# A change to a kernel

A Trainium2 kernel in raw Bass. Each change is traced through the code before it is run; then its result is given, and at the end why.

## The inputs

From the reference program:

~~~python
D_MODEL = 1024
BATCH = 1
SEQ = 512
DEPTH = 1
HG_HEADS = 4
HG_DK = 128
HG_DV = 128
HG_K = HG_HEADS * HG_DK
HG_V = HG_HEADS * HG_DV
HG_CHUNK = 64
NSA_HEADS = 8
NSA_KV = 2
NSA_DH = 64
NSA_HPG = NSA_HEADS // NSA_KV
NSA_Q = NSA_HEADS * NSA_DH
NSA_KVW = NSA_KV * NSA_DH
CMP_BLOCK = 32
CMP_STRIDE = 16
CMP_HID = 128
SEL_BLOCK = 64
SEL_TOPK = 8
WINDOW = 512
Q_BLOCK = 128
FORCE_BONUS = 1000.0
REL_BUCKETS = 32
REL_MAX_DIST = 1024
D_FF = 4 * D_MODEL
EPS = 1e-6
NEG_BIG = -1e30
_SPLITS = (HG_K, HG_K, HG_V, HG_V, NSA_Q, NSA_KVW, NSA_KVW, NSA_KVW, NSA_KVW, NSA_KVW, NSA_KVW, 3 * NSA_HEADS, D_MODEL, D_MODEL)
IN_COLS = sum(_SPLITS)
kernel_name = "hybrid_hgrn2_nsa_block"
_drawn_inputs = setup_inputs
def setup_inputs(seed: int = 0) -> dict:
    key = jax.random.key(seed)
    ks = jax.random.split(key, 17)
    f32 = jnp.float32
    def nrm(k, shape, scale):
        return jax.random.normal(k, shape, f32) * scale
    def gain(k, shape):
        return 1.0 + 0.02 * jax.random.normal(k, shape, f32)
    return {
        "x": nrm(ks[0], (BATCH, SEQ, D_MODEL), 1.0),
        "rel_bias": nrm(ks[1], (REL_BUCKETS, NSA_HEADS), 0.5),
        "hg_lb_logits": nrm(ks[2], (DEPTH, HG_K), 0.5),
        "norm_mix": gain(ks[3], (DEPTH, D_MODEL)),
        "w_in": nrm(ks[4], (DEPTH, D_MODEL, IN_COLS), D_MODEL ** -0.5),
        "hg_out_gain": gain(ks[5], (DEPTH, HG_DV)),
        "nsa_qk_gain": gain(ks[6], (DEPTH, 4, NSA_DH)),
        "cmp_pos": nrm(ks[7], (DEPTH, 2, CMP_BLOCK, NSA_DH), 0.02),
        "cmp_w1": nrm(ks[8], (DEPTH, 2, CMP_BLOCK * NSA_DH, CMP_HID), (CMP_BLOCK * NSA_DH) ** -0.5),
        "cmp_b1": nrm(ks[9], (DEPTH, 2, CMP_HID), 0.01),
        "cmp_w2": nrm(ks[10], (DEPTH, 2, CMP_HID, NSA_DH), CMP_HID ** -0.5),
        "w_branch_a": nrm(ks[11], (DEPTH, HG_V, D_MODEL), HG_V ** -0.5),
        "w_branch_b": nrm(ks[12], (DEPTH, NSA_Q, D_MODEL), NSA_Q ** -0.5),
        "w_out": nrm(ks[13], (DEPTH, D_MODEL, D_MODEL), D_MODEL ** -0.5),
        "norm_mlp": gain(ks[14], (DEPTH, D_MODEL)),
        "w_up": nrm(ks[15], (DEPTH, D_MODEL, D_FF), D_MODEL ** -0.5),
        "w_down": nrm(ks[16], (DEPTH, D_FF, D_MODEL), 0.5 * D_FF ** -0.5),
    }
def setup_inputs(seed=0):
    import zlib
    import numpy as np
    out = dict(_drawn_inputs(seed))
    spreads = {}
    factors = {'norm_mix': 3.583,
     'hg_out_gain': 7.643,
     'nsa_qk_gain': 8.0,
     'cmp_pos': 35.0,
     'cmp_b1': 57.837,
     'norm_mlp': 15.783,
     'rel_bias': 5.58}
    for name, (base, spread) in spreads.items():
        noise = np.random.default_rng([zlib.crc32(name.encode()), seed]).standard_normal(out[name].shape)
        drawn = base * np.exp(spread * noise) if base else spread * noise
        out[name] = jnp.asarray(drawn.astype(out[name].dtype))
    for name, factor in factors.items():
        out[name] = (out[name] * factor).astype(out[name].dtype)
    return out
~~~

## The kernel

This version passes the check below. Parts that the changes do not touch are left out, as marked.

~~~python
from contextlib import ExitStack
import numpy as np
import concourse.bass as bass
from concourse import mybir
F32 = mybir.dt.float32
F32R = mybir.dt.float32r
U8 = mybir.dt.uint8
ACT = mybir.ActivationFunctionType
ALU = mybir.AluOpType
AX_X = mybir.AxisListType.X
P = 128
D = 1024
S = 512
KT = D // P
ST = S // P
HG = 4
NH = 8
DH = 64
# ... lines 19 to 24 left out
NSPLIT = 2
# ... lines 26 to 28 left out
TW = 640
CHUNKS = [f"{a}{h}" for h in range(HG) for a in "fq"] + [f"i{c}" for c in range(4)]
CHUNKS += ["kc", "vc", "ks", "kw", "nq0", "nq1", "nq2", "nq3", "m0", "m1", "m2"]
# ... lines 32 to 34 left out
N_STRAIGHT = len(CHUNKS)
HALVES = 2
UP_T = FF // P // HALVES
N_CHUNKS = N_STRAIGHT + HALVES * (UP_T + KT * UP_T // KT)
AT = {name: n for n, name in enumerate(CHUNKS)}
# ... lines 40 to 46 stand in the diff
MCOLS = 280
FOLD_KB = 206
NM = [3, 3, 2]
def build_block(nc, xT, w, oh, masks, ident_in, small_in, w2, rel, scratch, skewed, out):
    with ExitStack() as ctx:
        base = (nc.sbuf_base + 31) // 32 * 32
        def at(name, kb, shape, dt=F32):
            return nc.alloc_sbuf_tensor_at(name, shape, dt, offset=base + int(kb * 1024))
        def sem(name):
            return ctx.enter_context(nc.semaphore(name))
        ones = at("ones", 0, [P, P])
# ... lines 58 to 61 left out
        small = at("small", 3.75, [P, 128])
        g_mix, g_mlp = small[:, 0:8], small[:, 8:16]
        g_hg, g_q, g_kc, g_ks, g_kw, b1_k, b1_v = (small[:, n:n + 1] for n in range(16, 23))
        pos_k, pos_v = small[:, 23:39], small[:, 39:55]
        eps = small[:, 64:65]
        hhi = at("hhi", 4.5, [P, KT, S], F32R)
        hlo = at("hlo", 20.5, [P, KT, S], F32R)
# ... lines 69 to 77 stand in the diff
        f = at("f", 92.5, [P, HG, S])
        e = at("e", 100.5, [P, HG, S])
        tot = at("tot", 100.5, [P, HG * S])
        sc = at("sc", 108.5, [P, HG, 10, P])
        near = at("near", 156.5, [P, 16, 32])
        v_i = at("v_i", 128.5, [P, ST, S])
        gs = at("gs", 136.5, [P, HG, S])
        oahi = at("oahi", 144.5, [P, HG, S], F32R)
        oalo = at("oalo", 152.5, [P, HG, S], F32R)
# ... lines 87 to 91 left out
        rstd = at("rstd", 184.5, [P, 2, S])
# ... lines 93 to 98 left out
        bias = at("bias", 100.5, [P, NH, S])
# ... lines 100 to 104 left out
        vc = at("vc", 176.5, [P, 2, DH])
# ... lines 106 to 118 left out
        mins = small[:, 80:88].rearrange("p (r g) -> p r g", r=4)
        mc, sumc, okc = (cst[:, n:n + 8] for n in (136, 144, 160))
        wcs = [cst[:, 152:160], small[:, 96:104]]
        w2_k, w2_v = cst[:, 168:296], cst[:, 296:360]
        relx = at("relx", 198.5, [33, NH])
        ohs = at("ohs", 199.5, [33, TW])
        line = at("line", 202.5, [NH, TW - 128])
        line2 = at("line2", 198.75, [NH, 128])
# ... lines 127 to 131 left out
        bank = [ctx.enter_context(nc.psum_tensor(f"bank{n}", [P, 512], F32)) for n in range(8)]
        w_landed = [sem(f"w_landed{n}") for n in range(NRAW)]
        w_split = sem("w_split")
        w_open = sem("w_open")
# ... lines 136 to 142 stand in the diff
        bias_in = sem("bias_in")
        x_again = sem("x_again")
        set_up = sem("set_up")
        lines_copied = sem("lines_copied")
        y_read = sem("y_read")
        gs_raw = sem("gs_raw")
        free = [sem("bank0_read"), sem("bank1_read")]
        stat_in = sem("stat_in")
        stat_out = sem("stat_out")
        rs_ready = sem("rs_ready")
        rs_used = sem("rs_used")
# ... lines 154 to 159 stand in the diff
        decayed = sem("decayed")
        sc_done = sem("sc_done")
        near_placed = sem("near_placed")
        raw_placed, xf_clear = sem("raw_placed"), sem("xf_clear")
# ... lines 164 to 186 left out
        mix_f, mix_hi, mix_lo = sem("mix_f"), sem("mix_hi"), sem("mix_lo")
        x2_ready, x2_sq, sq_sum = sem("x2_ready"), sem("x2_sq"), sem("sq_sum")
        relu_d, u_t, u_f, u_hi, u_lo = (sem(n) for n in ("relu_d", "u_t", "u_f", "u_hi", "u_lo"))
        y_ready, y_out = sem("y_ready"), sem("y_out")
# ... lines 191 to 197 stand in the diff
        users += ["ga4", "ga5", "ga6", "ga7"] + [f"gb{n}" for n in range(KT)] + [f"wo{n}" for n in range(KT)]
        USE = {name: n for n, name in enumerate(users)}
        U0 = len(users)
        def bank_of(name):
            return bank[USE[name] % 2]
        block = ctx.enter_context(nc.Block())
        @block.sync
# ... lines 205 to 215 stand in the diff
            with sp.Fori(0, (N_CHUNKS - FIRST) // 4) as i:
                for j in range(4):
                    sp.wait_ge(w_split, 4 * i + (FIRST + j - NRAW + 1))
                    load(4 * i + (FIRST + j), (FIRST + j) % NRAW)
        @block.gpsimd
        def _(pool):
            def split(c, raw, two):
                pool.tensor_scalar(whi[:, two, :], wraw[:, raw, :], 1.0, 0.0, ALU.mult, ALU.add).then_inc(w_hi, 1)
                pool.wait_ge(w_hi, c + 1)
                pool.tensor_tensor(wlo[:, two, :], wraw[:, raw, :], whi[:, two, :].bitcast(F32),
                                   ALU.subtract).then_inc(w_split, 1)
            def split_straight(c):
                pool.wait_ge(w_landed[c % NRAW], 16 * (c // NRAW + 1))
                if c >= NSPLIT:
                    pool.wait_ge(w_used, c - NSPLIT + 1)
# ... lines 231 to 238 stand in the diff
            def scale(t):
                gi, qb = divmod(t, 4)
                i, b = divmod(gi, 2)
                n = (qb + 1) * P
                pool.wait_ge(w_ready, t + 1)
                for g in range(2):
                    p_ = p_ring[:, t % 3, g, 0:n]
                    c = 3 * (4 * g + i) + 1 + b
                    pool.tensor_scalar(p_, p_, rinv[:, t % 4, g:g + 1], gate3[:, qb, c:c + 1], ALU.mult, ALU.mult
                                       ).then_inc(p_scaled[g], 1)
            for t in range(NT):
                if t in GB_AFTER:
                    split_straight(AT[GB_AFTER[t]] + 1)
                scale(t)
            for c in range(AT["gb7"] + 2, POOL_FIRST):
                split_straight(c)
            with pool.Fori(0, (N_CHUNKS - POOL_FIRST) // 4) as i:
                for j in range(4):
                    c = POOL_FIRST + j
                    pool.wait_ge(w_landed[c % NRAW], 16 * i + 16 * (c // NRAW + 1))
                    pool.wait_ge(w_used, 4 * i + (c - NSPLIT + 1))
                    pool.sem_inc(w_open, 1)
                    split(4 * i + c, c % NRAW, c % NSPLIT)
        @block.tensor
        def _(pe):
            def take(name):
                c = AT[name]
                pe.wait_ge(w_split, c + 1)
                return whi[:, c % NSPLIT, :], wlo[:, c % NSPLIT, :]
            def claim(name):
                n = USE[name]
                if n >= 2:
                    pe.wait_ge(free[n % 2], n // 2)
                return bank[n % 2]
# ... lines 273 to 276 left out
            def project(name, hi=None, lo=None, each_k=None):
                hi = hhi if hi is None else hi
                lo = hlo if lo is None else lo
                wh, wl = take(name)
                to = claim(name)
                for k in range(KT):
                    if each_k is not None:
                        each_k(k)
                    c = slice(k * P, k * P + P)
# ... lines 286 to 305 stand in the diff
                for name, nk in zip(names, tiles):
                    wh, wl = take(name)
                    for kk in range(nk):
                        c = slice(kk * cols, kk * cols + cols)
                        for t in range(ST):
                            to = bank[2 + t][:, 0:cols]
                            hh, hl = hhi[:, k, t * P:t * P + P], hlo[:, k, t * P:t * P + P]
                            pe.matmul(to, hh, wh[:, c], start=k == 0, stop=False)
                            pe.matmul(to, hh, wl[:, c], start=False, stop=False)
                            last = pe.matmul(to, hl, wh[:, c], start=False, stop=k == KT - 1)
                        k += 1
                    last.then_inc(w_used, 1)
                    yield
            pe.wait_ge(lines_copied, 2)
# ... lines 320 to 328 left out
            def own(pair):
                to = None
                for h in (2 * pair, 2 * pair + 1):
                    pe.wait_ge(kq_ready, h + 1)
                    to = sc_bank() if to is None else to
                    for t in range(ST):
                        c = h % 2 * P + 32 * t
                        for j in range(4):
                            at_ = slice(t * P + 32 * j, t * P + 32 * j + 32)
                            last = pe.matmul(to[32 * j:32 * j + 32, c:c + 32], k_dec[:, h, at_], q_raw[:, h, at_],
# ... lines 339 to 341 left out
            def near_level(n):
                m = LEVELS[n]
                pe.wait_ge(decayed, n + 1)
                to = sc_bank()
# ... lines 346 to 356 left out
            def level_32():
                pe.wait_ge(decayed, 6)
                to = sc_bank()
# ... lines 360 to 368 left out
            def level_64():
                pe.wait_ge(decayed, 7)
                for pair in range(2):
                    to = sc_bank()
# ... lines 373 to 378 left out
            def level_128():
                pe.wait_ge(decayed, 8)
                for pair in range(2):
                    to = sc_bank()
# ... lines 383 to 388 left out
            def level_256(hs):
                pe.wait_ge(decayed, 9)
                for h in hs:
                    to = sc_bank()
# ... lines 393 to 427 left out
            def hidden(j, half):
# ... lines 429 to 436 left out
                last.then_inc(w_used, 1)
            def fold_hidden(j):
                pe.wait_ge(set_up, 4)
# ... lines 440 to 454 left out
            to = claim("cmp_k")
            pe.matmul(to[:, 0:64], w2_k, gel[0], start=True, stop=True).then_inc(cmp_out, 1)
# ... lines 457 to 462 left out
            def mixed_values(h):
                to = bank[2 + h]
# ... lines 465 to 480 left out
            to = claim("cmp_v")
# ... lines 482 to 573 left out
            pe.wait_ge(oa_lo, HG)
# ... lines 575 to 577 left out
            for n in range(KT):
                wh, wl = take(f"ab{n}")
                for j, (hi, lo) in enumerate(((oahi, oalo), (obhi, oblo))):
# ... lines 581 to 584 left out
                    to = bank[2 + (2 * n + j) % 4]
# ... lines 586 to 588 left out
                last.then_inc(w_used, 1)
# ... lines 590 to 593 left out
            def up_tile(c, r, i):
                slot, b = c % NSPLIT, r % 2
                pe.wait_ge(w_split, 4 * i + (c + 1))
                pe.wait_ge(free[b], 2 * i + r // 2)
# ... lines 598 to 603 left out
                last.then_inc(w_used, 1)
            for half in range(HALVES):
# ... lines 606 to 608 left out
                for j in range(peeled):
                    up_tile(c0 + j, r0 + j, 0)
                    if j == 0:
                        pe.wait_ge(stat_in, 13)
                        pe.matmul(bank[2][:], ones[:], tmp[:], start=True, stop=True).then_inc(stat_out, 1)
# ... lines 614 to 618 left out
                with pe.Fori(0, KT // 2) as i:
                    for j in range(2):
                        b = (r0 + j) % 2
                        pe.wait_ge(free[b], i + (r0 + j) // 2)
                        for part in range(2):
                            slot = (c0 + 2 * j + part) % NSPLIT
# ... lines 625 to 627 left out
                                if j == 0:
                                    pe.wait_ge(u_lo, half * UP_T + kk + 1)
                                c = slice(k * P, k * P + P)
                                last = three(bank[b][:], whi[:, slot, c], wlo[:, slot, c], uhi[:, kk, :],
                                             ulo[:, kk, :], kk == 0, kk == 15)
# ... lines 633 to 639 stand in the diff
            steps = [0]
            def link(ins):
                steps[0] += 1
                ins.then_inc(act_step, 1)
# ... lines 644 to 676 stand in the diff
                act.sem_inc(free[USE[f"f{h}"] % 2], 1)
                act.sem_inc(f_exp, 1)
                act.wait_ge(w_used, AT[f"q{h}"] + 1)
                link(act.activation(q_raw[:, h, :], bank_of(f"q{h}")[:], ACT.Copy))
                act.sem_inc(free[USE[f"q{h}"] % 2], 1)
                act.sem_inc(q_copied, 1)
            act.wait_ge(line_out, 32)
            act.dma_start(skewed, bass.AP(tensor=scratch.tensor, offset=P - 1, ap=[[TW, NH], [-1, P], [1, S]])
                          ).then_inc(skew_out, 16)
            act.wait_ge(w_used, AT["i3"] + 1)
            for t in range(ST):
                act.activation(v_i[:, t, :], bank[2 + t][:], ACT.Copy).then_inc(tok_copied, 1)
            squares = [0]
            def raw_and_square(name, raw):
                act.wait_ge(w_used, AT[name] + 1)
                act.activation(raw, bank_of(name)[:], ACT.Copy).then_inc(raw_copied, 1)
                if squares[0] >= 2:
                    act.wait_ge(stat_out, squares[0])
                link(act.activation(sq[:, squares[0] % 2, :], bank_of(name)[:], ACT.Square))
                act.sem_inc(free[USE[name] % 2], 1)
                act.sem_inc(stat_in, 1)
                squares[0] += 1
            def blocks(j):
                name = ("kc", "vc")[j]
                act.wait_ge(xf_clear, 1)
                act.wait_ge(w_used, AT[name] + 1)
                raw = bank_of(name)
                for par in range(2):
                    for g in range(2):
                        v = raw[64 * g:64 * g + 64, :].rearrange("p (n b two) -> p b n two", b=8, two=2)
                        for a in range(2):
                            last = act.activation(xf[j][64 * par:64 * par + 64, 8 * a:8 * a + 8, g, 0:NCMP],
                                                  v[:, :, a:a + NCMP, par], ACT.Copy)
                last.then_inc(raw_placed, 1)
                act.wait_ge(raw_placed, j + 1)
                act.sem_inc(free[USE[name] % 2], 1)
# ... lines 713 to 739 left out
            for n in range(2):
                act.wait_ge(sc_done, SC_128 + n + 1)
                act.activation(sc[:, 2 * n:2 * n + 2, 4:6, :].rearrange("p h b t -> p h (b t)"),
                               bank[6 + n][:].rearrange("p (h t) -> p h t", h=2), ACT.Copy).then_inc(sc_kept[n], 1)
            act.wait_ge(w_used, AT["m2"] + 1)
            for t in range(ST):
                act.activation(v_sw[:, t, :], bank[2 + t][:, 0:256], ACT.Copy)
                act.activation(gate3[:, t, :], bank[2 + t][:, 256:MCOLS], ACT.Exp, scale=-1.0).then_inc(tok_copied, 1)
            def gelu_exp(j):
                act.wait_ge(csum, j + 1)
                act.activation(hid[:, 3 * j + 2, :], hid[:, 3 * j + 1, :], ACT.Exp,
                               scale=-2.0 * 0.7978845608028654).then_inc(cexp, 1)
            def copy_hidden(j):
                act.wait_ge(w_used, AT[f"c{j}1"] + 1)
                if j:
                    act.wait_ge(folded, j)
                act.activation(hraw[:], bank[4 + j][:, 0:256], ACT.Copy).then_inc(hraw_ready, 1)
            def copy_g(h):
                name = f"g{h}"
                act.wait_ge(w_used, AT[name] + 1)
                link(act.activation(gs[:, h, :], bank_of(name)[:], ACT.Copy))
                act.sem_inc(free[USE[name] % 2], 1)
            def copy_256(h):
                act.wait_ge(sc_done, SC_128 + 2 + h + 1)
                act.activation(sc[:, h, 6:10, :].rearrange("p b t -> p (b t)"), bank[6 + h % 2][:],
                               ACT.Copy).then_inc(sc_kept[h % 2], 1)
            def copy_gate(name):
                act.wait_ge(w_used, AT[name] + 1)
                act.activation(gates[:, "ab".index(name[1]), int(name[2]), :], bank_of(name)[:], ACT.Copy
                               ).then_inc(free[USE[name] % 2], 1)
# ... lines 770 to 781 left out
            act.sem_inc(free[USE["cmp_k"] % 2], 1)
            act.sem_inc(stat_in, 1)
# ... lines 784 to 786 left out
            def square_o(h):
                act.wait_ge(o_done, h + 1)
                act.wait_ge(stat_out, 7 if h < 2 else 7 + h)
                act.activation(sq[:, h % 2, :], bank[2 + h][:], ACT.Square).then_inc(stat_in, 1)
# ... lines 791 to 796 left out
            for h in range(HG):
# ... lines 798 to 802 left out
                act.activation(oahi[:, h, :], o_ring[:, h % 2, :], ACT.Copy).then_inc(oa_hi, 1)
                if h == 0:
                    act.wait_ge(skew_out, 16)
                    act.dma_start(bias[:], skewed.rearrange("h p u -> p h u")).then_inc(bias_in, 16)
            copy_gate("ga4")
            for qb in range(ST):
# ... lines 809 to 811 left out
                act.activation(pcv, pcv, ACT.Exp, scale=-1.0).then_inc(cp_ready, 1)
                copy_gate(("ga5", "ga6", "ga7", "gb0")[qb])
                act.wait_ge(cpT_done, qb + 1)
                act.activation(pcT[:, :, qb * P:qb * P + P], bank[4][:, 0:256].rearrange("p (g t) -> p g t", g=2),
                               ACT.Copy).then_inc(cpT_copied, 1)
            copy_gate("gb1")
            def evacuate(t):
# ... lines 819 to 822 left out
                to = (pt_low, pt_high)[qb // 2][gi % 2]
                c = qb % 2 * P
                act.activation(to[:, 0, 0:qb + 1, c:c + P], bank[4][:, 0:(qb + 1) * P].rearrange("p (k q) -> p k q", q=P),
                               ACT.Copy).then_inc(pt_ready[0], 1)
            def out_high(i):
                for g in range(2):
                    act.wait_ge(pv_done[g], 4 * i + 4)
                act.activation(obhi[:, i, :], bank[6 + i % 2][:], ACT.Copy).then_inc(ob_hi, 1)
# ... lines 831 to 846 left out
            for name in ("gb6", "gb7"):
                act.wait_ge(free[USE[name] % 2], USE[name] // 2 + 1)
# ... lines 849 to 852 left out
            for n in range(KT):
                act.wait_ge(mix_f, n + 1)
                act.activation(hhi[:, n, :], rstd[:, n % 2, :], ACT.Copy).then_inc(mix_hi, 1)
            for n in range(KT):
                act.wait_ge(x2_ready, n + 1)
                act.activation(ghi[:, n, :], x2[:, n, :], ACT.Copy, scale=g_mlp[:, n:n + 1]).then_inc(h_hi, 1)
                if n >= 2:
                    act.wait_ge(sq_sum, n - 1)
                act.activation(sq[:, n % 2, :], x2[:, n, :], ACT.Square).then_inc(x2_sq, 1)
            outs[0] += 1
            act.wait_ge(stat_out, outs[0])
            link(act.activation(rstd[:, 0, :], bank[2][:], ACT.Ln, scale=1.0 / D, bias=eps))
            act.activation(rstd[:, 0, :], rstd[:, 0, :], ACT.Exp, scale=-1.0).then_inc(rs_ready, 1)
            for half in range(HALVES):
# ... lines 867 to 869 left out
                with act.Fori(0, UP_T // 4) as i:
                    for j in range(4):
                        b, s = (r0 + j) % 2, j % 2
                        act.wait_ge(w_used, 4 * i + (c0 + j + 1))
                        act.activation(r_ring[:, s, :], bank[b][:], ACT.Relu).then_inc(relu_d, 1)
                        act.wait_ge(u_f, 4 * i + (t0 + j + 1))
                        act.activation(uhi[:, 4 * i + j, :], u_ring[:, s, :], ACT.Copy).then_inc(u_hi, 1)
# ... lines 877 to 881 left out
        def _(dve):
            steps = [0]
            def link(ins):
                steps[0] += 1
                ins.then_inc(dve_step, 1)
                dve.wait_ge(dve_step, steps[0])
            def leave(ins, name):
                ins.then_inc(free[USE[name] % 2], 1)
            dve.memset(ones[:], 1.0).then_inc(set_up, 1)
            link(dve.memset(pair_ones[:], 0.0))
            dve.memset(pair_ones[0:64, 0:64], 1.0)
            dve.memset(eps, EPS)
# ... lines 894 to 917 stand in the diff
            link(dve.tensor_scalar(g_q, g_q, -(DH ** -0.5), None, ALU.mult))
# ... lines 919 to 925 stand in the diff
            for h in range(HG):
                dve.wait_ge(f_exp, h + 1)
                link(dve.tensor_scalar(f[:, h, :], e[:, h, :], BIG, 1.0, ALU.min, ALU.add))
                link(dve.reciprocal(f[:, h, :], f[:, h, :]))
                link(dve.scalar_tensor_tensor(k_dec[:, h, :], e[:, h, :], BIG, f[:, h, :], ALU.min, ALU.mult))
                dve.wait_ge(q_copied, h + 1)
                dve.tensor_tensor(q_dec[:, h, :], q_raw[:, h, :], f[:, h, :], ALU.mult).then_inc(kq_ready, 1)
            dve.wait_ge(kq_ready, HG)
            dve.sem_inc(decayed, 1)
            flat = near[:].rearrange("p x c -> p (x c)")
# ... lines 936 to 941 left out
            for m in LEVELS[1:]:
                tot_at[m] = (o_, HG * S // m)
                o_ += HG * S // m
# ... lines 945 to 948 left out
            def advance(n):
                m = LEVELS[n]
                nb = HG * S // (2 * m)
# ... lines 952 to 954 left out
                dve.tensor_tensor(totals(2 * m).rearrange("p (n one) -> p n one", one=1), t[:, :, 0:1], t[:, :, 1:2],
                                  ALU.mult)
                dve.tensor_tensor(kv[:, :, 0, :], kv[:, :, 0, :], t[:, :, 1:2].broadcast_to([P, nb, m]), ALU.mult)
                link(dve.tensor_tensor(qv[:, :, 1, :], qv[:, :, 1, :], t[:, :, 0:1].broadcast_to([P, nb, m]),
                                       ALU.mult))
                dve.sem_inc(decayed, 1)
            def keep_near(n):
                m = LEVELS[n]
                to = flat.rearrange("p (n two m) -> p n two m", two=2, m=m)
                dve.copy_predicated(to[:, :, 1, :], mask[:, n * 256:n * 256 + 256].rearrange("p (n m) -> p n m", m=m),
                                    bank[6 + n % 2][:, 0:256].rearrange("p (n m) -> p n m", m=m)
                                    ).then_inc(sc_kept[n % 2], 1)
            def keep_32():
                for j in (0, 2):
                    rows, c = slice(32 * j, 32 * j + 32), slice(32 * j + 32, 32 * j + 64)
                    last = dve.tensor_copy(sc[rows, :, 0:4, c],
                                           bank[7][rows, :].rearrange("p (h t c) -> p h t c", h=HG, t=4))
# ... lines 972 to 978 left out
            def norm(raw, gain):
                n = normed_n[0]
                dve.wait_ge(rs_ready, n + 2)
                dve.wait_ge(raw_copied, n + 1)
                link(dve.scalar_tensor_tensor(raw, raw, gain, rstd[:, (n + 1) % 2, :], ALU.mult, ALU.mult))
                dve.sem_inc(rs_used, 1)
                dve.sem_inc(normed, 1)
                normed_n[0] += 1
            def leave_stat(name):
                dve.sem_inc(free[USE[name] % 2], 1)
# ... lines 989 to 993 left out
                                             pos_.rearrange("p (n one) -> p n one", one=1).broadcast_to([P, 16, NCMP]),
                                             ALU.add)
                last.then_inc(xc_f, 1)
            def blocks_low(j):
# ... lines 998 to 1003 stand in the diff
            positions(0)
            keep_own(1)
            positions(1)
            blocks_low(0)
            blocks_low(1)
            for n in range(7):
# ... lines 1010 to 1017 left out
                if n >= 1:
                    name, raw, gain = (("st_ks", ksn[:], g_ks), ("st_kw", kwn[:], g_kw), ("st_q0", qn[:, 0, :], g_q),
                                       ("st_q1", qn[:, 1, :], g_q), ("st_q2", qn[:, 2, :], g_q),
# ... lines 1021 to 1028 left out
            for j in range(2):
# ... lines 1030 to 1032 left out
                link(dve.tensor_tensor(t_, u_, u_, ALU.mult))
                link(dve.tensor_scalar(t_, t_, 0.044715, 1.0, ALU.mult, ALU.add))
                link(dve.tensor_tensor(t_, t_, u_, ALU.mult))
                link(dve.tensor_scalar(t_, t_, -50.0, None, ALU.max))
                dve.sem_inc(csum, 1)
# ... lines 1038 to 1040 left out
                dve.tensor_tensor(gel[j], u_, e_, ALU.mult).then_inc(gel_ready, 1)
            dve.wait_ge(rs_ready, 8)
# ... lines 1043 to 1049 left out
            dve.sem_inc(rs_used, 1)
            dve.sem_inc(kcn_ready, 1)
# ... lines 1052 to 1055 left out
            dve.sem_inc(vc_ready, 1)
            leave_stat("cmp_v")
            def oa_low(h):
                dve.wait_ge(oa_hi, h + 1)
                dve.tensor_tensor(oalo[:, h, :], o_ring[:, h % 2, :], oahi[:, h, :].bitcast(F32),
                                  ALU.subtract).then_inc(oa_lo, 1)
            for h in range(HG):
                dve.wait_ge(rs_ready, 9 + h)
# ... lines 1064 to 1068 left out
                dve.sem_inc(rs_used, 1)
                dve.sem_inc(o_free, 1)
                dve.tensor_tensor(o_, o_, gs[:, h, :], ALU.mult).then_inc(oa_f, 1)
# ... lines 1072 to 1077 left out
            def c_shift(qb):
# ... lines 1079 to 1094 left out
                dve.sem_inc(cs_shift, 1)
                dve.tensor_scalar(okc, mc, BIG / 10, None, ALU.is_lt)
            def c_weight(qb):
# ... lines 1098 to 1106 left out
                dve.tensor_tensor(pcv, pcv, by_head(wc).broadcast_to([P, NH, nc_]), ALU.mult).then_inc(cp_scaled, 1)
# ... lines 1108 to 1110 left out
            def shift(t, g):
# ... lines 1112 to 1116 left out
                dve.tensor_tensor_reduce(
                    out=p_ring[:, t % 3, g, 0:n], in0=bank[2 + g][:, 0:n], in1=bias[:, 4 * g + gi // 2, S - n:S],
                    scale=1.0, scalar=3.0e38, op0=ALU.add, op1=ALU.min, accum_out=mins[:, t % 4, g:g + 1]
# ... lines 1120 to 1123 left out
            def evacuate(t):
# ... lines 1125 to 1128 left out
                to = (pt_low, pt_high)[qb // 2][gi % 2]
# ... lines 1130 to 1132 left out
            def out_low(i):
                dve.wait_ge(ob_hi, i + 1)
                dve.tensor_tensor(oblo[:, i, :], bank[6 + i % 2][:], obhi[:, i, :].bitcast(F32),
                                  ALU.subtract).then_inc(ob_lo, 1)
# ... lines 1137 to 1147 left out
            def mix_low(n):
                dve.wait_ge(mix_hi, n + 1)
                dve.tensor_tensor(hlo[:, n, :], rstd[:, n % 2, :], hhi[:, n, :].bitcast(F32),
                                  ALU.subtract).then_inc(mix_lo, 1)
            for n in range(KT):
                dve.wait_ge(gate_sig, 2 if n < 4 else 4)
                dve.wait_ge(w_used, AT[f"ab{n}"] + 1)
                if n >= 2:
                    dve.wait_ge(mix_lo, n - 1)
                for j in range(2):
                    dve.tensor_tensor(gates[:, j, n, :], gates[:, j, n, :], bank[2 + (2 * n + j) % 4][:],
                                      ALU.mult).then_inc(y_read, 1)
                dve.wait_ge(y_read, 2 * n + 2)
                dve.tensor_tensor(rstd[:, n % 2, :], gates[:, 0, n, :], gates[:, 1, n, :], ALU.add).then_inc(mix_f, 1)
# ... lines 1162 to 1165 left out
            def g_low(n):
                dve.wait_ge(h_hi, KT + n + 1)
                dve.scalar_tensor_tensor(glo[:, n, :], x2[:, n, :], g_mlp[:, n:n + 1], ghi[:, n, :].bitcast(F32),
                                         ALU.mult, ALU.subtract).then_inc(g_lo, 1)
            for n in range(KT):
                dve.wait_ge(w_used, AT[f"wo{n}"] + 1)
                link(dve.tensor_tensor(x2[:, n, :], x2[:, n, :], bank_of(f"wo{n}")[:], ALU.add))
                dve.sem_inc(x2_ready, 1)
                leave_stat(f"wo{n}")
                g_low(n)
                dve.wait_ge(x2_sq, 4 + n + 1)
# ... lines 1177 to 1180 left out
                dve.sem_inc(sq_sum, 1)
            dve.sem_inc(stat_in, 1)
            dve.wait_ge(rs_ready, 13)
            for half in range(HALVES):
# ... lines 1185 to 1187 left out
                with dve.Fori(0, UP_T // 4) as i:
                    for j in range(4):
                        b, s = (r0 + j) % 2, j % 2
                        dve.wait_ge(relu_d, 4 * i + (t0 + j + 1))
                        dve.tensor_tensor(t_ring[:, s, :], bank[b][:], rstd[:, 0, :], ALU.mult).then_inc(u_t, 1)
                        dve.wait_ge(u_t, 4 * i + (t0 + j + 1))
                        dve.tensor_tensor(u_ring[:, s, :], t_ring[:, s, :], r_ring[:, s, :], ALU.mult).then_inc(u_f, 1)
                        dve.wait_ge(u_hi, 4 * i + (t0 + j + 1))
                        dve.sem_inc(free[b], 1)
                        dve.tensor_tensor(ulo[:, 4 * i + j, :], u_ring[:, s, :], uhi[:, 4 * i + j, :].bitcast(F32),
                                          ALU.subtract).then_inc(u_lo, 1)
                c0 += UP_T
                r0 += UP_T
                with dve.Fori(0, KT // 2) as i:
                    for j in range(2):
                        b = (r0 + j) % 2
                        dve.wait_ge(w_used, 4 * i + (c0 + 2 * j + 2))
                        if half == 0:
                            dve.tensor_tensor(x2[:, 2 * i + j, :], x2[:, 2 * i + j, :], bank[b][:], ALU.add
                                              ).then_inc(free[b], 1)
                        else:
# ... lines 1209 to 1211 left out
                            dve.sem_inc(free[b], 1)
def make_oh():
# ... lines 1214 to 1218 left out
    oh = np.zeros((33, TW), np.float32)
# ... lines 1220 to 1229 left out
def lay_out(inputs):
# ... lines 1231 to 1233 left out
    hq, hf_, hi, hg, nq, kc, vc, ks, vs, kw, vw, ng, ga, gb = (
# ... lines 1235 to 1266 left out
    at = N_STRAIGHT
# ... lines 1268 to 1307 left out
~~~

## The check

Each version is built for the chip and then run in the instruction-level simulator with its race detector on. The run must end, and the outputs must be finite and agree with the reference within bounds. A version can fail by a data race, a semaphore race, a deadlock, NaN or inf, wrong values, a read of memory that it has not written, or a refusal by the build. The simulator fills memory that was never written with NaN and refuses most reads of bytes that still belong to an earlier tile.

## Change 1, to the kernel above

~~~diff
--- before.py
+++ after.py
@@ -40,7 +40,7 @@
 FIRST = N_CHUNKS % 4 + 4
 POOL_FIRST = N_CHUNKS % 4 + 48
 SMALL = 55
-N_CONSTS = 6
+N_CONSTS = 5
 NT = 32
 LAG = 2
 GB_AFTER = {1: "gb2", 6: "gb3", 12: "gb4", 18: "gb5", 24: "gb6", 31: "gb7"}
@@ -69,9 +69,11 @@
         wraw = at("wraw", 36.5, [P, NRAW, CW])
         wsp = at("wsp", 52.5, [P, 2, NSPLIT, CW], F32R)
         whi, wlo = wsp[:, 0], wsp[:, 1]
-        x0 = at("x0", 68.5, [P, KT, S])
-        xsq = at("xsq", 84.5, [P, KT, S])
-        hf = at("hf", 100.5, [P, 4, S])
+        xsq = at("xsq", 68.5, [P, KT, S])
+        x0 = at("x0", 84.5, [P, KT, S])
+        xhi = at("xhi", 128.5, [P, KT, S], F32R)
+        xlo = at("xlo", 144.5, [P, KT, S], F32R)
+        hf = at("hf", 160.5, [P, 4, S])
         q_raw = at("q_raw", 68.5, [P, HG, S])
         q_dec = at("q_dec", 76.5, [P, HG, S])
         k_dec = at("k_dec", 84.5, [P, HG, S])
@@ -136,7 +138,7 @@
         w_hi = sem("w_hi")
         w_used = sem("w_used")
         x_in = [sem(f"x_in{n}") for n in range(4)]
-        consts_in = sem("consts_in")
+        consts_in, small_landed = sem("consts_in"), sem("small_landed")
         bias_line = sem("bias_line")
         line_out = sem("line_out")
         skew_out = sem("skew_out")
@@ -154,6 +156,8 @@
         act_step = sem("act_step")
         dve_step = sem("dve_step")
         hf_ready, h_hi = sem("hf_ready"), sem("h_hi")
+        x_hi, x_lo = sem("x_hi"), sem("x_lo")
+        first_out = sem("first_out")
         lo_ready = [sem("lo_even"), sem("lo_odd")]
         g_lo = sem("g_lo")
         f_exp, q_copied, kq_ready = sem("f_exp"), sem("q_copied"), sem("kq_ready")
@@ -191,7 +195,7 @@
         users = []
         for h in range(HG):
             users += [f"f{h}", f"q{h}"]
-        users = ["stat_x"] + users + ["kc", "vc", "ks", "kw", "st_ks", "nq0", "st_kw", "nq1", "st_q0", "nq2", "st_q1",
+        users = users + ["kc", "vc", "ks", "kw", "st_ks", "nq0", "st_kw", "nq1", "st_q0", "nq2", "st_q1",
                  "nq3", "st_q2", "st_q3", "g0", "g1", "g2", "cmp_k", "g3", "st_kc", "ga0", "st_o0", "cmp_v"]
         for h in range(1, HG):
             users += [f"ga{h}", f"st_o{h}"]
@@ -205,11 +209,10 @@
         def _(sp):
             def load(c, slot):
                 sp.dma_start(wraw[:, slot, :], w[c]).then_inc(w_landed[slot], 16)
+            load(0, 0)
             for n in range(4):
                 sp.dma_start(x0[:, 2 * n:2 * n + 2, :], xT[:, 2 * n:2 * n + 2, :]).then_inc(x_in[n], 16)
-                if n >= 2:
-                    load(n - 2, n - 2)
-            for c in range(2, FIRST):
+            for c in range(1, FIRST):
                 if c >= NRAW:
                     sp.wait_ge(w_split, c - NRAW + 1)
                 load(c, c % NRAW)
@@ -231,8 +234,8 @@
                 split(c, c % NRAW, c % NSPLIT)
             for c in range(AT["gb2"] + 1):
                 split_straight(c)
-                if c == NSPLIT - 1:
-                    for k in range(1, KT, 2):
+                if c in (2, 3):
+                    for k in (4 * c - 7, 4 * c - 5):
                         pool.wait_ge(h_hi, k + 1)
                         pool.tensor_tensor(hlo[:, k, :], hf[:, k % 4, :], hhi[:, k, :].bitcast(F32),
                                            ALU.subtract).then_inc(lo_ready[1], 1)
@@ -286,20 +289,28 @@
                     last = three(to[:], wh[:, c], wl[:, c], hi[:, k, :], lo[:, k, :], k == 0, k == KT - 1)
                 last.then_inc(w_used, 1)
             stats = [0]
-            def stat(name, matrix, squares, n=S):
+            def stat(name, matrix, squares, n=S, to=None):
                 stats[0] += 1
                 pe.wait_ge(stat_in, stats[0])
-                to = claim(name)
+                to = claim(name) if to is None else to
                 pe.matmul(to[:, 0:n], matrix, squares, start=True, stop=True).then_inc(stat_out, 1)
-            pe.wait_ge(set_up, 3)
-            stat("stat_x", ones[:], xsq[:, 0, :])
+            def x_split(k):
+                pe.wait_ge(x_lo, k + 1)
+            def x_stat(k):
+                if k == 5:
+                    pe.wait_ge(set_up, 3)
+                    stat("stat_x", ones[:], xsq[:, 0, :], to=bank[2])
+            project("f0", xhi, xlo, x_split)
+            project("q0", xhi, xlo, x_stat)
             pe.wait_ge(consts_in, 16 * N_CONSTS)
-            pe.matmul(bank[2][0:NH, 0:512], relx[:], ohs[:, 0:512], start=True, stop=True).then_inc(bias_line, 1)
-            pe.matmul(bank[3][0:NH, 0:P], relx[:], ohs[:, 512:TW], start=True, stop=True).then_inc(bias_line, 1)
+            pe.matmul(bank[3][0:NH, 0:512], relx[:], ohs[:, 0:512], start=True, stop=True).then_inc(bias_line, 1)
+            pe.matmul(bank[4][0:NH, 0:P], relx[:], ohs[:, 512:TW], start=True, stop=True).then_inc(bias_line, 1)
+            project("f1", xhi, xlo)
+            project("q1", xhi, xlo)
             def h_split(k):
                 pe.wait_ge(lo_ready[k % 2], k // 2 + 1)
-            for h in range(HG):
-                project(f"f{h}", each_k=h_split if h == 0 else None)
+            for h in range(2, HG):
+                project(f"f{h}", each_k=h_split if h == 2 else None)
                 project(f"q{h}")
             def token_major(names, tiles, cols):
                 k = 0
@@ -633,7 +644,8 @@
                             last.then_inc(w_used, 1)
         @block.scalar
         def _(act):
-            for dst, src in ((small[:, 0:SMALL], small_in), (relx[0:32, :], rel), (ohs[:], oh),
+            act.dma_start(small[:, 0:SMALL], small_in).then_inc(small_landed, 16)
+            for dst, src in ((relx[0:32, :], rel), (ohs[:], oh),
                              (ident[:], ident_in), (cst[:, 168:360], w2), (mask_f[:], masks)):
                 act.dma_start(dst, src).then_inc(consts_in, 16)
             act.preload_act_table_set("natural_log_exp_and_others")
@@ -644,33 +656,44 @@
                 act.wait_ge(act_step, steps[0])
             rs = [0]
             outs = [0]
-            def inverse_rms(name, dim, n=S):
+            def inverse_rms(name, dim, n=S, source=None):
                 outs[0] += 1
                 act.wait_ge(stat_out, outs[0])
                 to = rstd[:, rs[0] % 2, 0:n]
                 if rs[0] >= 2:
                     act.wait_ge(rs_used, rs[0] - 1)
-                link(act.activation(to, bank_of(name)[:, 0:n], ACT.Ln, scale=1.0 / dim, bias=eps))
+                source = bank_of(name) if source is None else source
+                link(act.activation(to, source[:, 0:n], ACT.Ln, scale=1.0 / dim, bias=eps))
                 act.activation(to, to, ACT.Exp, scale=-0.5).then_inc(rs_ready, 1)
                 rs[0] += 1
                 return to
+            def x_square(n):
+                act.activation(xsq[:, 2 * n:2 * n + 2, :], x0[:, 2 * n:2 * n + 2, :], ACT.Square).then_inc(x2_sq, 1)
+            act.wait_ge(small_landed, 16)
             for n in range(4):
                 act.wait_ge(x_in[n], 16)
-                act.activation(xsq[:, 2 * n:2 * n + 2, :], x0[:, 2 * n:2 * n + 2, :], ACT.Square).then_inc(x2_sq, 1)
+                for k in (2 * n, 2 * n + 1):
+                    act.activation(xhi[:, k, :], x0[:, k, :], ACT.Copy, scale=g_mix[:, k:k + 1]).then_inc(x_hi, 1)
+                if n:
+                    x_square(n - 1)
+            x_square(3)
             act.wait_ge(set_up, 3)
-            inverse_rms("stat_x", D)
+            inverse_rms("stat_x", D, source=bank[2])
             for k in range(KT):
                 act.wait_ge(hf_ready, k + 1)
                 act.activation(hhi[:, k, :], hf[:, k % 4, :], ACT.Copy).then_inc(h_hi, 1)
             act.wait_ge(bias_line, 2)
-            act.activation(line[:], bank[2][0:NH, 0:512], ACT.Copy, scale=-1.0).then_inc(lines_copied, 1)
-            act.activation(line2[:], bank[3][0:NH, 0:P], ACT.Copy, scale=-1.0).then_inc(lines_copied, 1)
+            act.activation(line[:], bank[3][0:NH, 0:512], ACT.Copy, scale=-1.0).then_inc(lines_copied, 1)
+            act.activation(line2[:], bank[4][0:NH, 0:P], ACT.Copy, scale=-1.0).then_inc(lines_copied, 1)
             act.wait_ge(lines_copied, 2)
             act.dma_start(scratch[:, 0:512], line[:]).then_inc(line_out, 16)
             act.dma_start(scratch[:, 512:TW], line2[:]).then_inc(line_out, 16)
-            for h in range(HG):
+            for h in range(2):
+                act.wait_ge(first_out, 2 * h + 1)
+                act.activation(e[:, h, :], e[:, h, :], ACT.Exp, scale=-1.0).then_inc(f_exp, 1)
+            for h in range(2, HG):
                 act.wait_ge(w_used, AT[f"f{h}"] + 1)
-                if h == 0:
+                if h == 2:
                     for parity in range(2):
                         act.wait_ge(lo_ready[parity], KT // 2)
                 link(act.activation(e[:, h, :], bank_of(f"f{h}")[:], ACT.Exp, scale=-1.0))
@@ -894,24 +917,50 @@
             dve.memset(pair_ones[64:128, 64:128], 1.0).then_inc(set_up, 1)
             dve.memset(relx[32:33, :], -BIG).then_inc(set_up, 1)
             link(dve.memset(sc[:, :, 0:4, :], 0.0))
-            for n in range(1, 4):
+            def x_low(k):
+                dve.wait_ge(x_hi, k + 1)
+                dve.scalar_tensor_tensor(xlo[:, k, :], x0[:, k, :], g_mix[:, k:k + 1], xhi[:, k, :].bitcast(F32),
+                                         ALU.mult, ALU.subtract).then_inc(x_lo, 1)
+            def x_sum(n):
                 dve.wait_ge(x2_sq, n + 1)
                 link(dve.tensor_tensor(xsq[:, 0:2, :], xsq[:, 0:2, :], xsq[:, 2 * n:2 * n + 2, :], ALU.add))
+            dve.wait_ge(small_landed, 16)
+            for k in range(KT):
+                x_low(k)
+                if k == 5:
+                    x_sum(1)
+            x_sum(2)
+            x_sum(3)
             dve.tensor_tensor(xsq[:, 0, :], xsq[:, 0, :], xsq[:, 1, :], ALU.add).then_inc(stat_in, 1)
             dve.wait_ge(consts_in, 16 * N_CONSTS)
             def low(k):
                 dve.wait_ge(h_hi, k + 1)
                 dve.tensor_tensor(hlo[:, k, :], hf[:, k % 4, :], hhi[:, k, :].bitcast(F32),
                                   ALU.subtract).then_inc(lo_ready[0], 1)
-            dve.wait_ge(rs_ready, 1)
-            dve.sem_inc(free[USE["stat_x"] % 2], 1)
-            for k in range(KT):
+            def normalized(k):
                 if k >= 4:
                     dve.wait_ge(lo_ready[k % 2], (k - 4) // 2 + 1)
                 dve.scalar_tensor_tensor(hf[:, k % 4, :], x0[:, k, :], g_mix[:, k:k + 1], rstd[:, 0, :], ALU.mult,
                                          ALU.mult).then_inc(hf_ready, 1)
                 if k % 2:
                     low(k - 1)
+            def first_output(name, to):
+                dve.wait_ge(w_used, AT[name] + 1)
+                dve.tensor_tensor(to, bank_of(name)[:], rstd[:, 0, :], ALU.mult).then_inc(first_out, 1)
+                dve.wait_ge(first_out, AT[name] + 1)
+                dve.sem_inc(free[USE[name] % 2], 1)
+            def q_output(h):
+                first_output(f"q{h}", q_raw[:, h, :])
+                dve.sem_inc(q_copied, 1)
+            dve.wait_ge(rs_ready, 1)
+            first_output("f0", e[:, 0, :])
+            q_output(0)
+            for k in range(4):
+                normalized(k)
+            first_output("f1", e[:, 1, :])
+            for k in range(4, KT):
+                normalized(k)
+            q_output(1)
             dve.wait_ge(hf_ready, KT)
             dve.sem_inc(rs_used, 1)
             dve.tensor_tensor(fold[:], ident[:, 0:64], ident[:, 64:P], ALU.add).then_inc(set_up, 1)
@@ -919,7 +968,6 @@
             dve.tensor_copy(mask[:, 0:5 * 256].rearrange("p (l t c) -> p l t c", l=5, t=16),
                             mask_f[:, 0:5 * 16].rearrange("p (l one c) -> p l one c", l=5, one=1)
                             .broadcast_to([P, 5, 16, 16]))
-            dve.memset(near[:], 0.0)
             link(dve.tensor_copy(mask[:, 5 * 256:].rearrange("p (t c) -> p t c", t=8),
                                  mask_f[:, 5 * 16:].rearrange("p (one c) -> p one c", one=1)
                                  .broadcast_to([P, 8, 32])))
@@ -998,6 +1046,7 @@
                 dve.wait_ge(xc_hi, j + 1)
                 dve.tensor_tensor(xsp[j][:, :, 1, :], xf[j][:].rearrange("p n g c -> p n (g c)"),
                                   xsp[j][:, :, 0, :].bitcast(F32), ALU.subtract).then_inc(xc_lo, 1)
+            link(dve.memset(near[:], 0.0))
             dve.memset(xf[0][:], 0.0)
             dve.memset(xf[1][:], 0.0).then_inc(xf_clear, 1)
             keep_own(0)
~~~

### Trace

1. Hunks in order.
 - `N_CONSTS` goes 6 to 5.
 - `xsq` moves to 68.5 KB, `x0` to 84.5, `hf` to 160.5. New `xhi` is at 128.5 and `xlo` at 144.5, 16 KB each.
 - Semaphores `small_landed`, `x_hi`, `x_lo`, `first_out` are added.
 - `stat_x` leaves `users`, so every `USE` drops by one.
 - SP loads chunk 0 first, then x, then chunks 1 up to FIRST.
 - Pool forms odd `hlo` tiles after chunks 2 and 3.
 - PE projects f0, q0, f1, q1 from `xhi`/`xlo`, with the statistic in bank 2 and the bias lines in banks 3 and 4.
 - ACT makes `xhi`, the squares, and exps `e[0]`, `e[1]` in place.
 - DVE makes `xlo`, scales the first four outputs by `rstd`, and increments `q_copied` for h=0,1.
 - The `near` memset moves to just before `keep_own(0)`.

2. Constants. After `small` leaves the loop, the tuple holds relx, ohs, ident, cst and mask_f: five DMAs, 80 increments, and 16*5 = 80. ACT and DVE both wait `small_landed` 16 before reading `g_mix`. `relx[32:33]` is written by DVE under `set_up` 3, which PE awaits at k=5 of q0, before the `relx` matmuls. `eps` is memset before that third increment, and ACT waits for it before Ln. Closed.

3. Early layout. `xsq` is 68.5–84.5, `x0` 84.5–100.5, `e` 100.5–108.5, `sc` 108.5–128.5, `xhi` 128.5–144.5, `xlo` 144.5–160.5, `hf` 160.5–168.5. The `sc` memset stops exactly where `xhi` starts. The placement of `mask`, `mask_f`, `ident` and `cst` is in lines left out, so overlap of those with `xhi`, `xlo` or `hf` cannot be decided.

4. Reuse of the early buffers.
 - `q_output(0)` writes 68.5–70.5, which is `xsq[:,0]`. Its reader is the `stat_x` matmul, and DVE has passed `rs_ready` 1, which follows `stat_out` 1.
 - `q_output(1)` writes `xsq[:,1]`, read only by linked sums and by the add behind `stat_in`.
 - `k_dec` and `f` cover `x0`. ACT's reads are behind `x_hi` 8 and `x2_sq` 4, both awaited by DVE, and DVE's own are behind `hf_ready` 8.
 - `near` at 156.5 covers `xlo[:,6]`, last read by q1, and DVE waited `w_used` 4.
 - `v_i` covers `xhi`, and ACT waits `w_used` for i3.
 All close.

5. x split and squares. ACT order is hi0, hi1; hi2, hi3, sq0; hi4, hi5, sq1; hi6, hi7, sq2; sq3. DVE does `x_low` 0..5, then `x_sum(1)` needs `x2_sq` 2, which is met after sq1. `x_sum(2)` and `x_sum(3)` need 3 and 4. The later `x2_sq` waits begin at `4 + n + 1`, matching four increments. The x0 DMA is ordered for DVE through `x_in`, ACT and `x_hi`. Operands all start at partition 0. Closed.

6. PE start. f0 is USE 0, bank 0; q0 is USE 1, bank 1; neither waits on free. f0 waits `x_lo` k+1. In q0 at k=5 `stat` waits `stat_in` 1, which DVE posts without needing any output of q0, so no cycle. The statistic uses start=True in bank 2 while q0 accumulates in bank 1; per the Trainium skill's PSUM page a first matmul clears bits only in its own 2 KiB bank. q0's partial sum survives.

7. Banks 2 to 4. ACT's Ln reads bank 2, and its copies read banks 3 and 4 before `lines_copied` 2. PE waits `lines_copied` 2 before the token-major work in banks 2–5. ACT finished Ln through `link` earlier. No collision.

8. Shift of `USE`. Does parity break the ring? Claim n waits `free[n%2] >= n//2`, the count of earlier same-parity uses. Apart from the removed first use, each name still follows the same name two places back. f1 (2) needs free[0] 1, q1 (3) free[1] 1, f2 (4) free[0] 2, q2 (5) free[1] 2. U0 becomes odd (57), but the printed tail uses `(r0 + j) % 2` and `(r0 + j) // 2`: for r0=57, j=0 gives bank 1 and 28, j=1 gives bank 0 and 29. The prior uses in 0..56 are 28 odd and 29 even. It closes in printed lines; the peeling lines are left out.

9. Circular wait among Pool, DVE, ACT and PE?
 - Pool: split 2 needs `w_used` 1, then k=1,3 need `h_hi` 2 and 4.
 - DVE: f0 (`w_used` 1), q0 (2), normalized 0..3, without Pool's help. ACT then gives `h_hi` 1..4.
 - Pool: split 3 needs `w_used` 2, so `w_split` reaches 4, and k=5,7 wait `h_hi` 6, 8.
 - DVE: f1 needs `w_used` 3; PE has `w_split` 3 and free[0] 1. Normalized 5 needs `lo_ready[1]` 1 and 7 needs 2, both given after chunk 2.
 - q1 needs `w_split` 4, already there. Pool's chunk 4 needs `w_used` 3. ACT's exps come after `h_hi` 8, and nothing before that needs them.
 No cycle.

10. `hf` slots. normalized(7) rewrites slot 3 after `lo_ready[1]` 2, which covers k=3. ACT's read precedes each low through `h_hi`. Closed. Pool's reads of k=5,7 are ordered for DVE only once ACT passes `lo_ready` at h=2 and posts `f_exp` 3; the mask copies between fall on unprinted addresses.

11. Values. `rstd` is indexed by token on the free axis and alike on all partitions, and the projection is linear, so W·(x·g)·rstd equals W·h. `first_out` counts f0=1, q0=2, f1=3, q1=4, matching `AT[name] + 1`; ACT waits 1 and 3. `rstd[:,0]` is released by `rs_used` only after q1's output is awaited. Closed.

12. `q_copied` now has two producers: DVE for h=0,1 and ACT for h=2,3. Is ACT's first increment ordered after DVE's second? DVE does `sem_inc(free[1])` and then `sem_inc(q_copied)`. ACT's q2 increment follows PE's claim, which needs only the free increment. These two are therefore unordered. The only printed waiter is DVE, with `wait_ge(q_copied, h + 1)`, after both own increments in program order. Waits 1 and 2 are already met by them. Wait 3 needs ACT's first as well, and wait 4 ACT's second, which follows the first. No other increment can stand in. Logically closed, though a detector that demands a total order of increments would object.

13. `near` memset. It is linked and stands before `keep_own(0)` and before `xf_clear`. The unlinked first mask copy is followed on DVE by the linked second one. The printed users (`keep_near`, through `flat`) are function bodies called later. Closed as far as printed.

14. Weighing. No printed line leads to a certain fault. The riskiest new access is `q_output(0)` writing over `xsq[:,0]`, closed by `dve.wait_ge(rs_ready, 1)`. Remaining risks are the mixed producers of `q_copied` and unprinted buffers near 128–168 KB. The forecast is that the change passes.

Verdict before the run: it passes the check (chance of passing: 66 in 100).

### Result

The version passed the check. It also gave the right result on a Trainium2 chip.

## Why change 1 passed

A near version failed with a semaphore race:

~~~text
SemaphoreRace: DVE (I-4844) waits for semaphore $112 consts_in >= 16, which can be met by Activation (I-4054) (incremented it to 16) and also by Activation (I-4058) (incremented it to 80): on hardware the wait may pass after either.
~~~

From that version to this one:

~~~diff
--- before.py
+++ after.py
@@ -41,5 +41,5 @@
 POOL_FIRST = N_CHUNKS % 4 + 48
 SMALL = 55
-N_CONSTS = 6
+N_CONSTS = 5
 NT = 32
 LAG = 2
@@ -139,5 +139,5 @@
         w_used = sem("w_used")
         x_in = [sem(f"x_in{n}") for n in range(4)]
-        consts_in = sem("consts_in")
+        consts_in, small_landed = sem("consts_in"), sem("small_landed")
         bias_line = sem("bias_line")
         line_out = sem("line_out")
@@ -645,5 +645,6 @@
         @block.scalar
         def _(act):
-            for dst, src in ((small[:, 0:SMALL], small_in), (relx[0:32, :], rel), (ohs[:], oh),
+            act.dma_start(small[:, 0:SMALL], small_in).then_inc(small_landed, 16)
+            for dst, src in ((relx[0:32, :], rel), (ohs[:], oh),
                              (ident[:], ident_in), (cst[:, 168:360], w2), (mask_f[:], masks)):
                 act.dma_start(dst, src).then_inc(consts_in, 16)
@@ -669,5 +670,5 @@
             def x_square(n):
                 act.activation(xsq[:, 2 * n:2 * n + 2, :], x0[:, 2 * n:2 * n + 2, :], ACT.Square).then_inc(x2_sq, 1)
-            act.wait_ge(consts_in, 16)
+            act.wait_ge(small_landed, 16)
             for n in range(4):
                 act.wait_ge(x_in[n], 16)
@@ -924,5 +925,5 @@
                 dve.wait_ge(x2_sq, n + 1)
                 link(dve.tensor_tensor(xsq[:, 0:2, :], xsq[:, 0:2, :], xsq[:, 2 * n:2 * n + 2, :], ALU.add))
-            dve.wait_ge(consts_in, 16)
+            dve.wait_ge(small_landed, 16)
             for k in range(KT):
                 x_low(k)
~~~

Easiest to break is the early read of `g_mix`. It is now read while the other constant DMAs may be in flight: ACT uses `scale=g_mix[:, k:k + 1]` for `xhi`, DVE uses it in `x_low`.

In the near version all six constant DMAs raised `consts_in` by 16, and both engines waited for 16. The message says that the DVE wait can be met by I-4054 (to 16) and also by I-4058 (to 80). By the printed order these are likely the first and fifth DMAs, `small` and `w2`. A wait races when an increment that it did not count can meet it instead and is ordered neither after the wait nor after the increments that it counted; the DMAs here have no such order. The Trainium skill's DMA page gives the hazard: completion is not first-in first-out per issuing engine, and DMAs sharing a semaphore can fill each other's count. So 16 did not prove that `small` had landed. ACT had the same wait; the message does not name it.

Here `act.dma_start(small[:, 0:SMALL], small_in).then_inc(small_landed, 16)` is the only increment of that semaphore, so 16 is its full count and means that DMA alone. The remaining five reach 5 * 16 = 80, and `16 * N_CONSTS` is 80, so the shared wait needs all of them and none can be substituted.

The trace in hindsight. The forecast was right. Step 2 decided it, with 80 and `small_landed` 16, but it never asked why `small` needs its own semaphore. Step 14 ranked `q_output(0)` as riskiest instead.

Step 3, "The `sc` memset stops exactly where `xhi` starts", is false: it clears `0:4` of each head and ends at 123.5 + 2 = 125.5 KB; the tile ends at 128.5.

Step 4, "`v_i` covers `xhi`", is false: `v_i` ends at 136.5 KB; `gs` covers the other half.

Step 9, "without Pool's help", is false: `w_used` 1 and 2 need Pool's `w_split` 1 and 2. No cycle follows.

Steps 3, 8, 10 and 13 leaned on left-out lines; the passes show no fault there. Step 12's doubt over two producers of `q_copied` is settled for the detector: it did not object.

To carry over. When a change makes an engine read one DMA's data before the rest of a group has landed, check that its wait can be met by that DMA alone, since a partial count on a shared semaphore can be met by another whose increment is ordered neither after the wait nor after the increments that it counts, and recount the total for those left.
